# A change to a kernel

A Trainium2 kernel in raw Bass. Each change is traced through the code before it is run; then its result is given, and at the end why.

## The inputs

From the reference program:

~~~python
D_MODEL = 1024
BATCH = 1
SEQ = 1024
DEPTH = 2
F32 = jnp.float32
EPS = 1e-6
Q_BLOCK = 128
ROPE_THETA = 500000.0
ROT_FRACTION = 4
SSD_HEADS = 4
SSD_HEAD_DIM = 64
SSD_D_INNER = SSD_HEADS * SSD_HEAD_DIM
SSD_GROUPS = 2
SSD_STATE = 128
SSD_CONV = 4
SSD_CONV_DIM = SSD_D_INNER + 2 * SSD_GROUPS * SSD_STATE
SSD_CHUNK = 128
DSA_HEADS = 4
DSA_HEAD_DIM = 64
IDX_HEADS = 8
IDX_DIM = 64
IDX_TOPK_MAX = 256
MLA_HEADS = 4
MLA_Q_RANK = 256
MLA_KV_RANK = 128
MLA_NOPE = 64
MLA_ROPE = 32
MLA_V = 64
FOX_HEADS = 4
FOX_HEAD_DIM = 64
FOX_FORGET_BIAS_INIT = 2.0
MIX_WIDTH = SSD_D_INNER + DSA_HEADS * DSA_HEAD_DIM + MLA_HEADS * MLA_V + FOX_HEADS * FOX_HEAD_DIM
IN_COLS = sum(IN_SPLITS)
MOE_GROUPS = 4
MOE_EXPERTS_PER_GROUP = 8
MOE_EXPERTS = MOE_GROUPS * MOE_EXPERTS_PER_GROUP
MOE_TOPK = 2
MOE_FF = 256
MOE_BLOCK = 128
kernel_name = 'hybrid_ssd_dsa_mla_fox_hmoe'
~~~

The reference program's inputs, by name, type and shape:

~~~text
x: float32 [1, 1024, 1024]
positions: int32 [1, 1024]
norm_mix: float32 [2, 1024]
w_in: float32 [2, 1024, 3184]
ssd_conv_w: float32 [2, 4, 768]
ssd_conv_b: float32 [2, 768]
ssd_dt_bias: float32 [2, 4]
ssd_a_log: float32 [2, 4]
ssd_d: float32 [2, 4]
ssd_norm: float32 [2, 256]
mla_q_norm: float32 [2, 256]
mla_w_uq: float32 [2, 256, 384]
mla_kv_norm: float32 [2, 128]
mla_w_ukv: float32 [2, 128, 512]
fox_f_bias: float32 [2, 4]
w_out: float32 [2, 1024, 1024]
norm_ffn: float32 [2, 1024]
router_group_w: float32 [2, 1024, 4]
router_group_b: float32 [2, 4]
router_expert_w: float32 [2, 1024, 32]
router_expert_b: float32 [2, 32]
expert_w_gate: float32 [2, 32, 1024, 256]
expert_w_up: float32 [2, 32, 1024, 256]
expert_w_down: float32 [2, 32, 256, 1024]
final_norm: float32 [1024]
~~~

## The kernel

This version passes the check below. Parts that the changes do not touch are left out, as marked.

~~~python
from contextlib import ExitStack
import numpy as np
import concourse.bass as bass
from concourse import mybir
F32 = mybir.dt.float32
I32 = mybir.dt.int32
BF16 = mybir.dt.bfloat16
F16 = mybir.dt.float16
ALU = mybir.AluOpType
ACT = mybir.ActivationFunctionType
AX_X = mybir.AxisListType.X
P = 128
# ... lines 13 to 15 left out
T = SEQ // P
K = D // P
HALF = 512
NH, HD = 4, 64
# ... lines 20 to 26 left out
EXPERTS = GROUPS * PER_GROUP
# ... lines 28 to 33 left out
QUAD_UNITS = 3
QUAD_SINGLES = QUAD_UNITS - 1
UNITS = QUADS * QUAD_UNITS
BLOCKS = UNITS + OVER
SLOT_ROWS = BLOCKS + 1
# ... lines 39 to 49 left out
        self.eng, self.sem, self.n = eng, sem, 0
# ... lines 51 to 56 left out
def trunk(nc, x_in, positions, norm_mix, w_in, conv_w, conv_b, dt_bias, a_log, ssd_d, ssd_norm,
# ... lines 58 to 61 left out
    with ctx:
# ... lines 63 to 68 left out
        G = sb("group_arena", [P, 17024])
# ... lines 70 to 72 left out
        before = sb("before", [P, P], BF16)
        ones_h = sb("ones_h", [P, P], BF16)
# ... lines 75 to 97 left out
        bits = sb("bits", [P, 31], I32)
        tok = sb("tok", [P, T])
        def g(off, *shape, dt=F32, parts=P):
            n = int(np.prod(shape))
            v = G[0:parts, off:off + n]
            if dt is not F32:
                v = v.bitcast(dt)
            if len(shape) == 2:
                v = v.rearrange("p (a b) -> p a b", a=shape[0])
            if len(shape) == 3:
                v = v.rearrange("p (a b c) -> p a b c", a=shape[0], b=shape[1])
            return v
        PS = [ctx.enter_context(nc.psum_tensor(f"bank{i}", [P, 2 * HALF], F32)) for i in range(4)]
        def bank(i):
            return PS[i // 2][:, (i % 2) * HALF:(i % 2 + 1) * HALF]
        layer_sems = []
        def sem(name):
            s = ctx.enter_context(nc.semaphore(name))
            layer_sems.append(s)
            return s
# ... lines 118 to 144 left out
        vec_chain = sem("vec_chain")
# ... lines 146 to 151 left out
        v2p = sem("vec_to_pe")
        p2v = sem("pe_to_vec")
# ... lines 154 to 183 left out
        o_taken = sem("o_taken")
        roped = sem("roped")
        fox_logs = sem("fox_logs")
        f_sums_in = sem("f_sums_in")
        fox_rows = sem("fox_rows")
        fox_rows_out = sem("fox_rows_out")
        fox_rows_in = sem("fox_rows_in")
        out_ready = sem("out_ready")
        out_taken = sem("out_taken")
        mla_w = sem("mla_w")
# ... lines 194 to 199 stand in the diff
        order_ready = sem("order_ready")
        xg_in = [sem(f"xg_in{i}") for i in range(QUAD_UNITS)]
        g_in = [sem(f"g_in{i}") for i in range(NW)]
        gu_in = [sem(f"gu_in{i}") for i in range(NW)]
        dn_in = [sem(f"dn_in{i}") for i in range(NW)]
        x_turned_lo = sem("x_turned_lo")
        x_turned = sem("x_turned")
        x_lo = sem("x_lo")
        x_hi = sem("x_hi")
        gu_done = sem("gu_done")
        g_done = sem("g_done")
        gate_done = sem("gate_done")
# ... lines 212 to 229 left out
        def wait_later(eng, s, value):
            if not (isinstance(value, int) and value == 0):
# ... lines 232 to 311 left out
        at, junk_at = 8640, 10944
        for t in NARROW:
            flipped[t] = g(at, (t + 1) * P)
            junk[t] = g(junk_at, (t + 1) * P // 2, dt=BF16)
            at += (t + 1) * P
# ... lines 317 to 320 left out
        pick_sign = g(8640, SEQ).bitcast(F16).rearrange("p (a n) -> p a n", a=2)
        pick_tie, pick_rank = g(9664, SEQ // 2).bitcast(F16), g(9664 + SEQ // 2, SEQ // 2).bitcast(F16)
# ... lines 323 to 325 left out
        hit_i = g(4272, T - 2, dt=I32)
# ... lines 327 to 358 left out
        pos_i = g(0, T, dt=I32)
        posf = g(8, T)
        one_i = g(16, 31, dt=I32)
        ang_n = g(64, T, 24)
        KINDS = {
            "dsa": dict(q=lambda h, t: qTd[:, h // 2, t * P:(t + 1) * P],
                        k=lambda h, a, b: (kTd, kTd_odd)[h % 2][:, a:b],
                        v=lambda h, b: vD[:, b, :], at=ATT_DSA, out=2),
            "mla": dict(q=lambda h, t: qTm[0:DQ, h, t * P:(t + 1) * P], k=lambda h, a, b: kTm[0:DQ, h, a:b],
                        v=lambda h, b: vM[:, b, h, :], at=ATT_MLA, out=4),
            "fox": dict(q=lambda h, t: qA[0:66, h, t * P:(t + 1) * P], k=lambda h, a, b: kA[0:66, h, a:b],
                        v=lambda h, b: fox_v[b // 4][:, b % 4, h, :], at=ATT_FOX, out=6),
# ... lines 371 to 385 left out
        def stats(tile, h, n, field):
            at = NH * (tile % 2) + h
            return st_[:, at:at + n, field]
# ... lines 389 to 392 left out
        O2 = g(1088, T, EXPERTS)
        M12 = g(1344, T * EXPERTS // 2, dt=BF16).rearrange("p (t e) -> p t e", t=T)
        rank = g(1600, T, EXPERTS)
        base = g(1856, EXPERTS)
        obase = g(1888, EXPERTS)
        cnt = g(1920, EXPERTS)
        sm = g(1952, 16, T)
        cande = g(2080, T, EXPERTS)
        cande2 = g(2336, T, EXPERTS)
        wts = g(16600, 2, T)
        dest_i = g(16616, 2, T, dt=I32)
        idx_i = g(16640, SLOT_ROWS, dt=I32)
        normed = g(4096, T, D)
        row_hot = g(12288, T * P, dt=F16).rearrange("p (k n t) -> p k n t", k=2, n=P)
        row_of_slot = g(13312, T * P // 2, dt=F16).rearrange("p (n t) -> p n t", n=P)
        blk_of_slot = g(13824, T * SLOT_ROWS // 2, dt=F16).rearrange("p (n t) -> p n t", n=SLOT_ROWS)
        blk_hot = g(14336, T * SLOT_ROWS, dt=F16).rearrange("p (k n t) -> p k n t", k=2, n=SLOT_ROWS)
        slot_at = g(15104, 2 * T, dt=F16).rearrange("p (a b) -> p a b", a=2)
        slot_at_i = g(15136, 2, 2 * T, dt=I32)
        more_i = g(15168, EXPERTS, dt=I32)
        iota_low = g(15200, EXPERTS)
        tok_h = g(15264, T // 2, dt=F16)
        key_bias = g(15296, EXPERTS)
        minus_h = g(15328, P // 2, dt=BF16)
        expert_h = g(15392, P // 2, dt=BF16)
        key_row = g(15456, EXPERTS, parts=EXPERTS)
        key_junk = g(15488, EXPERTS, parts=EXPERTS)
        key_col, rank_col, base_tmp, base_col, low_col = (g(15520 + i, 1, parts=EXPERTS) for i in range(5))
# ... lines 421 to 433 stand in the diff
        sg = g(13312, QUAD_UNITS, FF)
        av = g(14080, QUAD_UNITS, FF)
        aT = g(14848, QUAD_UNITS * 2, P).rearrange("p (s k) n -> p s k n", s=QUAD_UNITS)
        UNIT_W = ((0,), (1,), (2, 3))
        def gu_half(s, half):
            return bank((2, 3, 5)[(2 * s + half) % 3])[:, 0:FF]
        def unit_block(q, i):
            return QUAD_SINGLES * q + i if i < QUAD_SINGLES else SINGLES + q
        back = [(g(0, T // 2, D)[:, t, :] if t < T // 2 else g(12288, T // 2, D)[:, t - T // 2, :], YT[:, t, :])
                for t in range(T)]
        @block.sync
        def _(sp):
# ... lines 446 to 459 left out
            sp.dma_start(ys_dram[UNITS * P:, :].rearrange("(a p) d -> p a d", p=P),
                         YT[:, 0:1, :].to_broadcast([P, SLOT_ROWS - UNITS, D])).then_inc(setup_dma2, 16)
            layer_end(sp, -1)
            with sp.Fori(0, DEPTH) as l:
                def load_chunk(c):
                    if c >= 2:
                        sp.wait_ge(w_used, c - 1)
                    at = 0
                    spans = CHUNKS[c][0] if c < OUT_CHUNK else [((c - OUT_CHUNK) * HALF, (c - OUT_CHUNK + 1) * HALF)]
                    src = w_in if c < OUT_CHUNK else w_out
                    for a, b in spans:
                        sp.dma_start(WR[:, c % 2, :, at:at + b - a],
                                     src[l, :, a:b].rearrange("(k p) n -> p k n", p=P)).then_inc(w_loaded[c % 2], 16)
                        at += b - a
# ... lines 474 to 487 left out
                for i, (c, use, part, last_use) in enumerate(later):
# ... lines 489 to 492 left out
                    elif name == "foxv":
# ... lines 494 to 544 left out
                def chosen_expert(rank):
                    return sp.value_load(order_i[0:1, bass.ds(rank, 1)], min_val=0, max_val=EXPERTS - 1)
# ... lines 547 to 550 left out
                for s in range(2):
                    sp.wait_ge(xg_in[s], 16)
                load_gu(first_pair[1], 3)
                load_dn(first_pair[1], 3)
                def store_y(u, block, s):
                    sp.wait_ge(y_lo, u + 1)
                    settled(sp, y_hi, u + 1)
                    sp.dma_start(ys_dram[bass.ds(block * P, P), :], yb[:, s, :]).then_inc(y_out[s], 16)
                with sp.Fori(0, QUADS - 1) as quad:
                    for i, ws in enumerate(UNIT_W):
                        u = quad * QUAD_UNITS + i
                        next_ranks = [quad * 2 + (2 + w) if i < QUAD_SINGLES else quad * 2 + (SINGLES + w) for w in ws]
# ... lines 563 to 574 left out
                with sp.Fori(0, OVER) as j:
                    with sp.If(n_over > j):
                        u = j + UNITS
                        which = sp.value_load(over_i[0:1, bass.ds(j + 1, 1)], min_val=0, max_val=EXPERTS - 1)
# ... lines 579 to 596 left out
        def _(pool):
# ... lines 598 to 607 left out
            chain(pool.memset(ones_h[:, :], 1.0))
            chain(pool.affine_select(out=before[:, :], in_=ones_h[:, :], compare_op=ALU.is_gt, fill=0.0,
# ... lines 610 to 625 left out
            with pool.Fori(0, DEPTH) as l:
# ... lines 627 to 630 left out
                for b in range(30, -1, -1):
                    chain(pool.tensor_tensor(cand.bitcast(I32), cur.bitcast(I32), bits[:, b:b + 1], ALU.add))
                    pool.tensor_scalar(trial_bias[:, t:t + 1], cand, -SIGN_SCALE, None, ALU.mult).then_inc(trial_ready, 1)
                    pool.wait_ge(trial_counted, 31 - b)
                    chain(pool.tensor_scalar(hit, count, limit, cand, ALU.is_ge, ALU.mult))
                    chain(pool.tensor_scalar(cur, cur, hit, None, ALU.max))
                    if b == 12:
                        pool.wait_ge(lg_taken, len(IDX_UNITS))
                        chain(pool.memset(kTd_odd[0:HD, :], 0.0))
                    if b == 9:
                        chain(pool.tensor_copy(kTd_odd[HD:2 * HD, :], kTd[HD:2 * HD, :]))
                    if b == 6:
                        pool.memset(kTd[HD:2 * HD, :], 0.0).then_inc(keys_split, 1)
# ... lines 644 to 658 stand in the diff
                    with pool.If(n_over > j):
                        u = j + UNITS
                        pool.wait_ge(x_turned, u)
                        pool.tensor_copy(idx_cur, idx_i[:, bass.ds(u, 1)]).then_inc(over_idx, 1)
                        settled(pool, over_idx, j + 1)
                        pool.indirect_dma_start(
                            out=xg[:, 0, :], out_offset=None, in_=h2_dram,
                            in_offset=bass.IndirectOffsetOnAxis(ap=idx_cur, axis=0)).then_inc(xg_in[0], 16)
                        settled(pool, y_out[0], (j + (QUADS + 1)) * 16)
                for s in range(QUAD_UNITS):
                    pool.wait_ge(y_out[s], 16 * QUADS)
                for t in range(T):
                    for k in range(2):
                        pool.indirect_dma_start(
                            out=back[t][k], out_offset=None, in_=ys_dram,
                            in_offset=bass.IndirectOffsetOnAxis(ap=dest_i[:, k, t:t + 1], axis=0)
# ... lines 675 to 681 left out
        def _(pe):
            tr = Ring()
            def turn(pieces, wait=None):
# ... lines 685 to 687 left out
                for col, rows, src in pieces:
                    last = pe.transpose(bank(4 + r % 2)[0:rows, col:col + src.shape[0]], src,
# ... lines 690 to 692 left out
            def use_product(out, c, use, part, steps=range(K)):
                kind, _, at, width = use
                for k in steps:
                    w = WR[:, c % 2, k, at:at + width]
# ... lines 697 to 720 left out
            with pe.Fori(0, DEPTH) as l:
# ... lines 722 to 728 left out
                def project(chunks, before=lambda n: None):
                    for c, use, part, last_use in list(uses(chunks))[proj.n if chunks == SSD_CHUNKS else 0:]:
                        before(proj.n)
# ... lines 732 to 739 left out
                def attend(*kinds, extra=None):
                    p, pT, _ = KINDS[kinds[0]]["at"]
# ... lines 742 to 777 left out
                    def pair_values(both):
# ... lines 779 to 786 left out
                        for b in range(t + 1):
                            for i, (u, of_unit, h) in enumerate(both):
                                at = (of_unit * (t + 1) + b) * P
                                pe.matmul(O[i * HD:(i + 1) * HD, pair * P:(pair + 1) * P], KINDS[kind]["v"](h, b),
                                          pT[:, u % 2, at:at + P], start=(b == 0), stop=(b == t))
# ... lines 792 to 844 left out
                pe.wait_ge(v2p, 1)
                dt_a_all = dt_a.rearrange("p c h -> p (c h)")
                pe.matmul(bank(0)[:, 0:T * NH], up_to[:, :], dt_a_all, start=True, stop=True)
                pe.matmul(bank(0)[:, T * NH:2 * T * NH], ones[:, :], dt_a_all, start=True, stop=True).then_inc(p2v, 1)
                pe.wait_ge(silu_done, 1)
                def chunk_rows(c):
# ... lines 851 to 854 left out
                    for h in range(NH):
                        at = ssd_dd[c % 2][:, h * P:(h + 1) * P]
                        pe.matmul(at, dt_a[:, c, h:h + 1].to_broadcast([P, P]), up_to[:, :], start=True, stop=False)
                        m = pe.matmul(at, ident_h[:, :], masks_h[:, 1, :], start=False, stop=True)
# ... lines 859 to 899 left out
                def outputs_read(n):
# ... lines 901 to 907 left out
                    if n == first + 4:
                        pe.wait_ge(setup_dma2, 16)
                        pe.wait_ge(v2p, 2)
# ... lines 911 to 963 left out
                pe.wait_ge(v2p, 3)
# ... lines 965 to 1003 left out
                def route_tile(t):
# ... lines 1005 to 1009 left out
                        m = pe.matmul(bank(6)[:, t * 36:(t + 1) * 36], HT[:, k, t * P:(t + 1) * P], rw[:, k, :],
                                      start=(k == 0), stop=(k == K - 1))
                    if any(t == b - 1 for _, b in ROUTED):
                        m.then_inc(p2v, 1)
                for t in range(T):
                    out_product(t, 0)
                    if t >= 1:
                        turn_tile(t - 1)
                    out_product(t, 1)
                    if t >= 1:
# ... lines 1020 to 1025 stand in the diff
                        pe.matmul(X[:, a * EXPERTS:b * EXPERTS], before[:, :], M12[:, a:b, :].rearrange("p t e -> p (t e)"),
                                  start=(a == 0), stop=False)
                    for t in range(a, b):
                        for c, d in ((t + 1, b), (b, T)) if t == 0 else ((t + 1, T),):
                            if d > c:
                                for X in (bank(1), bank(7)):
                                    pe.matmul(X[:, c * EXPERTS:d * EXPERTS].rearrange("p (t e) -> p t e", t=d - c), ones_h[:, :],
                                              M12[:, t:t + 1, :].to_broadcast([P, d - c, EXPERTS]), start=False, stop=False)
                        pe.matmul(bank(4)[:, 0:EXPERTS], ones_h[:, :], M12[:, t, :], start=(t == 0), stop=False)
                        m = pe.matmul(bank(3)[:, 0:EXPERTS], ones_h[:, :], M12[:, t, :], start=(t == 0), stop=(t == T - 1))
                    return m
                def places():
                    row = ones_h[0:EXPERTS, :]
                    pe.matmul(bank(0)[:, 0:EXPERTS], expert_h[0:EXPERTS, :], at_rank, start=True, stop=True)
                    pe.matmul(bank(0)[:, EXPERTS:2 * EXPERTS], row, low_diag, start=True, stop=False)
                    pe.matmul(bank(0)[:, EXPERTS:2 * EXPERTS], minus_h[0:EXPERTS, :], base_diag, start=False, stop=True)
                    pe.matmul(bank(4)[:, 0:EXPERTS], row, low_diag, start=False, stop=True)
                    for X, diag in ((bank(1), low_diag), (bank(7), base_diag)):
                        m = pe.matmul(X[:, 0:T * EXPERTS].rearrange("p (t e) -> p t e", t=T), row,
                                      diag.unsqueeze(1).to_broadcast([EXPERTS, T, EXPERTS]), start=False, stop=True)
                    return m
                def keep_busy(n):
                    for _ in range(n):
# ... lines 1049 to 1068 stand in the diff
                    for k in range(4):
                        m = pe.transpose(bank(0)[:, k * P:(k + 1) * P], xg[:, s, k:D:K], ident[:, :])
                    m.then_inc(x_turned_lo, 1)
                def turn_x_hi(u, s):
                    wait_later(pe, x_hi, u)
                    for k in range(4):
                        m = pe.transpose(bank(1)[:, k * P:(k + 1) * P], xg[:, s, 4 + k:D:K], ident[:, :])
                    m.then_inc(x_turned, 1)
                def rows_of(ws, i):
                    return slice(0, P) if len(ws) == 1 else slice(i * HALF_P, (i + 1) * HALF_P)
                def gate_up(u, ws, s, n):
                    pe.wait_ge(x_lo, u + 1)
                    pe.wait_ge(x_hi, u + 1)
                    for half, (loaded, done) in enumerate(((g_in, g_done), (gu_in, gu_done))):
                        for w in ws:
                            pe.wait_ge(loaded[w], 16 * n)
                        for k in range(K):
                            for i, w in enumerate(ws):
                                rows = rows_of(ws, i)
# ... lines 1088 to 1093 stand in the diff
                    for k in range(2):
                        m = pe.transpose(bank(4)[:, k * P:(k + 1) * P], av[:, s, k:FF:2], ident[:, :])
                    m.then_inc(a_turned, 1)
                def down(u, ws, s, n):
                    pe.wait_ge(a_taken, u + 1)
                    for w in ws:
                        pe.wait_ge(dn_in[w], 16 * n)
                    wait_later(pe, y_lo, u)
                    wait_later(pe, y_hi, u)
                    for h in range(2):
                        for k in range(2):
                            for i, w in enumerate(ws):
                                rows = rows_of(ws, i)
                                m = pe.matmul(bank(6 + h)[rows, :], aT[:, s, k, rows], Wd[w][:, k, h * HALF:(h + 1) * HALF],
# ... lines 1108 to 1113 stand in the diff
                    for i, ws in enumerate(UNIT_W):
                        u, nx, before_ = q * QUAD_UNITS + i, (i + 1) % QUAD_UNITS, (i - 1) % QUAD_UNITS
                        gate_up(u, ws, i, q + 1)
                        finish = not (first and i == 0)
                        if finish:
                            turn_a(u - 1, before_)
                        if not (last and i == QUAD_UNITS - 1):
                            turn_x_lo(u + 1, nx, q + 1 if nx else q + 2)
                            turn_x_hi(u + 1, nx)
                        if finish:
                            down(u - 1, UNIT_W[before_], before_, q + 1 if i else q)
# ... lines 1125 to 1148 left out
        def _(act):
# ... lines 1150 to 1161 left out
            def copy_to(dst, rows=P, width=HALF, scale=None):
                def put(b):
                    src = b[0:rows, 0:width]
                    if len(dst.shape) == 3:
                        src = src.rearrange("p (a b) -> p a b", a=dst.shape[1])
                    if scale is None:
                        return act.activation(dst, src, ACT.Copy)
                    return act.activation(dst, src, ACT.Copy, scale=scale)
# ... lines 1170 to 1190 left out
            with act.Fori(0, DEPTH) as l:
# ... lines 1192 to 1200 left out
                def attend(*kinds, extra=None):
                    p, pT, spread = KINDS[kinds[0]]["at"]
# ... lines 1203 to 1210 left out
                    def spread_sums(tile):
                        act.wait_ge(o_ready, tile + 1)
                        act.activation(spread[:, tile % 2, :], bank(6 + tile % 2)[:, 256:512], ACT.Copy).then_inc(sums_spread, 1)
# ... lines 1214 to 1237 left out
                def put_ssd(b, name, part):
                    hs = slice(part * HALF, (part + 1) * HALF)
                    if name == "z":
                        act.activation(z[:, part, :], b[:, 0:256], ACT.Silu)
                        return act.activation(dt_rows[:, part, :], b[:, 256:260], ACT.Copy)
                    return act.activation(raw[:, name[1], 3 + part * HALF:3 + (part + 1) * HALF], b, ACT.Copy)
# ... lines 1244 to 1269 left out
                def put_filling(i):
                    n = proj.next()
                    act.wait_ge(proj_ready, n + 1)
                    act.activation(rowC[:, i, :], ssd_proj[:, 0:456], ACT.Copy).then_inc(proj_taken, 1)
# ... lines 1274 to 1292 left out
                def put_dsa(b, name, part):
                    return act.activation(rowI[:, part, :], b, ACT.Copy)
# ... lines 1295 to 1313 left out
                def relu_unit(u):
                    _, _, c0, c1 = IDX_UNITS[u]
                    n = lg.next()
                    at, w = (n % 2) * HALF, c1 - c0
# ... lines 1318 to 1320 left out
                    act.activation(rel[:, :, at:at + w], PS[n % 2][:, :].rearrange("p (i c) -> p i c", i=2)[:, :, 0:w],
# ... lines 1322 to 1337 left out
                def put_later(i):
# ... lines 1339 to 1345 left out
                    if name == "mla":
                        width = 416
                        act.activation(f_rows[:, part, :], later_bank(n)[:, 416:420], ACT.Copy)
                    act.activation(stage[:, i % 4, 0:width], later_bank(n)[:, 0:width], ACT.Copy,
# ... lines 1350 to 1373 left out
                def put_forget_sums(b):
                    return act.activation(f_sums.rearrange("p (h t) -> p t h", h=NH),
                                          b[:, 0:T * NH].rearrange("p (t h) -> p t h", t=T), ACT.Copy)
# ... lines 1377 to 1383 left out
                def gates_and_squares(t, h):
# ... lines 1385 to 1393 left out
                    if (t, h) == (4, 2):
                        take(copy_to(forget_rows[:, 0, :], rows=T * NH, width=P))
# ... lines 1396 to 1418 left out
                def take_q_k(t):
                    take(copy_to(qTm[0:DQ, :, t * P:(t + 1) * P], rows=DQ, scale=DQ ** -0.5))
                    take(copy_to(kTm[0:DQ, :, t * P:(t + 1) * P], rows=DQ))
                for t in range(T):
# ... lines 1423 to 1426 left out
                    act.activation(q_rows[:, t % 2, :], proj_bank(n)[:, 0:NH * DQ], ACT.Copy).then_inc(proj_taken, 1)
# ... lines 1428 to 1430 left out
                    chain(act.activation(k_rows[t % 2].rearrange("p (h w) -> p h w", h=NH)[:, :, 0:NOPE],
                                         kv[:, :, 0:NOPE], ACT.Copy))
                    act.activation(vM[:, t, :, :], kv[:, :, NOPE:], ACT.Copy).then_inc(proj_taken, 1)
# ... lines 1434 to 1446 left out
                chain(act.activation(msk[:, :, 0:GROUPS], msk[:, :, 0:GROUPS], ACT.Exp))
                chain(act.activation(sm[:, 5, :], sm[:, 5, :], ACT.Exp))
                act.sem_inc(a2v, 1)
                def take_x(u, s):
                    act.wait_ge(x_turned_lo, u + 1)
                    act.activation(xgT[:, s, 0:4, :], bank(0).rearrange("p (k n) -> p k n", k=4), ACT.Copy).then_inc(x_lo, 1)
                def gate(u, s):
                    act.wait_ge(g_done, u + 1)
                    act.activation(sg[:, s, :], gu_half(s, 0), ACT.Silu).then_inc(gate_done, 1)
                def take_y(u, s, n):
                    act.wait_ge(dn_done, u + 1)
# ... lines 1458 to 1463 stand in the diff
                        gate(u, i)
                        if not (last and i == QUAD_UNITS - 1):
                            take_x(u + 1, nx)
                        if not (first and i == 0):
                            take_y(u - 1, before_, q if i else q - 1)
                quad_of(0, first=True)
                quad_of(1)
                with act.Fori(2, QUADS - 1) as quad:
                    quad_of(quad)
                quad_of(QUADS - 1, last=True)
                take_y(UNITS - 1, QUAD_UNITS - 1, QUADS - 1)
                act.wait_ge(idx_ready, 2)
                n_over = act.value_load(over_i[0:1, 0:1], min_val=0, max_val=OVER)
                with act.Fori(0, OVER) as j:
                    with act.If(n_over > j):
                        take_x(j + UNITS, 0)
# ... lines 1480 to 1490 left out
        def _(dve):
# ... lines 1492 to 1524 left out
            def copy_to(dst, rows=P, width=HALF, scale=None):
                def put(b):
                    src = b[0:rows, 0:width]
# ... lines 1528 to 1553 left out
            with dve.Fori(0, DEPTH) as l:
# ... lines 1555 to 1569 left out
                def attend(*kinds, extra=None):
                    p, pT, spread = KINDS[kinds[0]]["at"]
# ... lines 1572 to 1636 left out
                dve.sem_inc(v2p, 1)
                barrier(dve, PHASE["ssd_proj"])
                dve.wait_ge(p2v, 1)
# ... lines 1640 to 1701 left out
                dve.sem_inc(v2p, 1)
# ... lines 1703 to 1722 left out
                def score(u):
                    t, pair, c0, c1 = IDX_UNITS[u]
                    n = lg.next()
                    at, w = (n % 2) * HALF, c1 - c0
                    s = scores[:, S_OFF[t] + c0:S_OFF[t] + c1]
                    dve.wait_ge(rel_ready, n + 1)
                    for i in range(2):
                        j = 2 * pair + i
                        if j == 0:
                            ins = dve.tensor_scalar(s, rel[:, i, at:at + w], wI[:, t, j:j + 1], None, ALU.mult)
                        else:
                            if i == 0:
                                dve.wait_ge(rel_taken, n)
                            ins = dve.scalar_tensor_tensor(s, rel[:, i, at:at + w], wI[:, t, j:j + 1], s, ALU.mult, ALU.add)
# ... lines 1737 to 1764 left out
                def search_flip(t):
                    cols = slice(t - 2, t - 1)
                    want, cur = thr[:, 2, cols], thr[:, 3, cols]
                    chain(dve.memset(cur.bitcast(I32), 0))
# ... lines 1769 to 1776 left out
                def take_trial(cols):
                    count, want, cur, cand = (thr[:, i, cols] for i in (0, 2, 3, 4))
                    chain(dve.tensor_tensor(hit_i[:, cols], count, want, ALU.is_ge))
                    chain(dve.copy_predicated(cur.bitcast(I32), hit_i[:, cols], cand.bitcast(I32)))
                def search_bit(b):
                    cols, wide = slice(0, T - 3), slice(T - 5, T - 3)
                    cur, cand = thr[:, 3, cols], thr[:, 4, cols]
                    chain(dve.tensor_tensor(cand.bitcast(I32), cur.bitcast(I32), bits[:, b:b + 1].to_broadcast([P, T - 3]),
# ... lines 1785 to 1790 left out
                def wide_end():
# ... lines 1792 to 1795 left out
                    chain(dve.tensor_tensor(cand.bitcast(I32), cur.bitcast(I32), bits[:, 0:1].to_broadcast([P, 3]), ALU.add))
# ... lines 1797 to 1815 left out
                def pick(t, part):
# ... lines 1817 to 1819 left out
                    if part == 0:
                        dve.wait_ge(signs_ready, t - 1)
                        chain(dve.tensor_scalar(tie, sgn, 0.0, None, ALU.is_equal))
# ... lines 1823 to 1833 left out
                def pick_and_norm(t, h):
# ... lines 1835 to 1848 left out
                    if (t, h) == (4, 2):
                        rows_turn = tr.n
                        take(copy_to(forget_rows[:, 0, :], rows=T * NH, width=P))
# ... lines 1852 to 1878 left out
                dve.sem_inc(v2p, 1)
# ... lines 1880 to 1885 left out
                def take_q_k(t):
                    take(copy_to(qTm[0:DQ, :, t * P:(t + 1) * P], rows=DQ, scale=DQ ** -0.5))
                    take(copy_to(kTm[0:DQ, :, t * P:(t + 1) * P], rows=DQ))
# ... lines 1889 to 1892 left out
                    kv = k_rows[t % 2].rearrange("p (h w) -> p h w", h=NH)[:, :, NOPE:]
                    chain(dve.tensor_copy(kv, rope_keys[:, t:t + 1, :].to_broadcast([P, NH, ROPE_D])))
                    dve.sem_inc(roped, 1)
                    if t >= 1:
                        take_q_k(t - 1)
                take_q_k(T - 1)
                barrier(dve, PHASE["mla_proj"])
                attend("mla", "fox")
                barrier(dve, PHASE["fox"])
                chain(dve.tensor_scalar(iota_low, iota_e, -1000.0, None, ALU.add))
                chain(dve.tensor_scalar(key_bias, iota_e, -1.0, float(EXPERTS - 1), ALU.mult, ALU.add))
# ... lines 1904 to 1909 stand in the diff
                chain(dve.tensor_copy(blk_of_slot, iota[:, 0:SLOT_ROWS].unsqueeze(2).to_broadcast([P, SLOT_ROWS, T])))
                gm, gi, gp, m1, m2, w2, i1, i2, d1, d2, t8 = (sm[:, i, :] for i in (0, 1, 2, 3, 4, 5, 6, 7, 8, 9, 10))
                def choose(i):
                    a, b = ROUTED[i]
                    n = b - a
                    dve.wait_ge(p2v, 2 + i)
                    chain(dve.tensor_tensor(RL[:, a:b, :], bank(6)[:, a * 36:b * 36].rearrange("p (t e) -> p t e", t=n),
                                            rbias[:, :].unsqueeze(1).to_broadcast([P, n, 36]), ALU.add))
                    gl, el = RL[:, a:b, 0:GROUPS], RL[:, a:b, GROUPS:]
                    tmp, other = cande[:, a:b, :], cande2[:, a:b, :]
                    def first_max(vals, w, m, idx, onehot, tmp):
                        chain(dve.tensor_reduce(m, vals, AX_X, ALU.max))
                        chain(dve.tensor_tensor(tmp, vals, m.unsqueeze(2).to_broadcast([P, n, w]), ALU.is_equal))
# ... lines 1923 to 1925 left out
                        chain(dve.tensor_tensor(onehot, iota_low[:, 0:w].unsqueeze(1).to_broadcast([P, n, w]),
                                                idx.unsqueeze(2).to_broadcast([P, n, w]), ALU.is_equal))
# ... lines 1928 to 1935 left out
                    chain(dve.tensor_tensor(M12[:, a:b, :], O1[:, a:b, :], O2[:, a:b, :], ALU.add))
                    if i >= 1:
                        dve.sem_inc(v2p, 1)
# ... lines 1939 to 1944 left out
                for t in range(T):
                    add_product(t, 0)
                    if t >= 1:
                        take_tile(t - 1)
                    add_product(t, 1)
                    norm_tile(t, 3 * T + t + 1, t + 1)
                    for i, (_, b) in enumerate(ROUTED[:-1]):
                        if t == b:
                            choose(i)
                take_tile(T - 1)
                choose(len(ROUTED) - 1)
                chain(dve.tensor_tensor(msk[:, :, 0:GROUPS], RL[:, :, 0:GROUPS], gm.unsqueeze(2).to_broadcast([P, T, GROUPS]),
# ... lines 1957 to 1962 stand in the diff
                chain(dve.scalar_tensor_tensor(key_junk, key_row, 1.0, ident[0:EXPERTS, 0:EXPERTS], ALU.mult, ALU.mult,
                                               accum_out=key_col))
                chain(dve.tensor_scalar(key_junk, key_row, key_col, 0.0, ALU.is_gt, ALU.add, accum_out=rank_col))
                chain(dve.tensor_scalar(base_tmp, rank_col, float(HALF_P), float(SINGLES * HALF_P), ALU.mult, ALU.add))
                chain(dve.scalar_tensor_tensor(base_col, rank_col, float(P), base_tmp, ALU.mult, ALU.min))
                chain(dve.tensor_scalar(low_col, rank_col, float(SINGLES), float(HALF_P), ALU.is_ge, ALU.mult))
                chain(dve.tensor_scalar(base_diag, ident_h[0:EXPERTS, 0:EXPERTS], base_col, None, ALU.mult))
# ... lines 1970 to 1975 stand in the diff
                to_low = bank(0)[:, EXPERTS:2 * EXPERTS]
                raised = bank(4)[:, 0:EXPERTS]
                past_cap = bank(1)[:, 0:T * EXPERTS].rearrange("p (t e) -> p t e", t=T)
                placed = bank(7)[:, 0:T * EXPERTS].rearrange("p (t e) -> p t e", t=T)
                FIRST_OVER = UNITS - 1
                chain(dve.tensor_scalar(more_i, raised, 1.0, -1.0, ALU.max, ALU.add))
                chain(dve.tensor_scalar(more_i, more_i, int(np.log2(P)), None, ALU.logical_shift_right))
                chain(dve.tensor_copy(base[:, :], more_i))
                chain(dve.tensor_tensor_scan(obase[:, :], ones[:, 0:EXPERTS], base[:, :], float(FIRST_OVER), ALU.mult, ALU.add))
                chain(dve.tensor_tensor(base[:, :], obase[:, :], base[:, :], ALU.subtract))
                chain(dve.scalar_tensor_tensor(base[:, :], base[:, :], float(P), to_low, ALU.mult, ALU.add))
# ... lines 1987 to 1992 stand in the diff
                chain(dve.tensor_reduce(sm[:, 8:10, :], chosen_at, AX_X, ALU.add))
                chain(dve.tensor_copy(dest_i[:, :, :], sm[:, 8:10, :]))
                at_i = dest_i.rearrange("p k t -> p (k t)")
                chain(dve.tensor_scalar(slot_at_i[:, 0, :], at_i, P - 1, None, ALU.bitwise_and))
                chain(dve.tensor_scalar(slot_at_i[:, 1, :], at_i, int(np.log2(P)), None, ALU.logical_shift_right))
                chain(dve.tensor_copy(slot_at, slot_at_i))
                for k in range(2):
                    ks = slice(k * T, (k + 1) * T)
                    chain(dve.tensor_tensor(blk_hot[:, k, :, :], blk_of_slot, slot_at[:, 1:2, ks].to_broadcast([P, SLOT_ROWS, T]),
                                            ALU.is_equal))
                    chain(dve.tensor_tensor(blk_hot[:, k, :, :], blk_hot[:, k, :, :],
                                            tok_h.unsqueeze(1).to_broadcast([P, SLOT_ROWS, T]), ALU.mult))
                    chain(dve.tensor_tensor(row_hot[:, k, :, :], row_of_slot, slot_at[:, 0:1, ks].to_broadcast([P, P, T]),
# ... lines 2006 to 2012 stand in the diff
                chain(dve.tensor_tensor(past, obase[:, :].unsqueeze(1).to_broadcast([P, OVER, EXPERTS]),
                                        iota[:, FIRST_OVER:FIRST_OVER + OVER].unsqueeze(2).to_broadcast([P, OVER, EXPERTS]), ALU.is_le))
                chain(dve.tensor_reduce(over_f[:, 1:OVER + 1], past, AX_X, ALU.add))
                chain(dve.tensor_scalar(over_f[:, :], over_f[:, :], float(EXPERTS - 1), None, ALU.min))
                chain(dve.tensor_copy(over_i[:, :], over_f[:, :]))
                dve.sem_inc(idx_ready, 1)
                dve.wait_ge(a2v, 5)
                chain(dve.tensor_reduce(gp, msk[:, :, 0:GROUPS], AX_X, ALU.add))
                chain(dve.tensor_scalar(t8, w2, 1.0, None, ALU.add))
                chain(dve.tensor_tensor(gp, gp, t8, ALU.mult))
                chain(dve.reciprocal(wts[:, 0, :], gp))
                chain(dve.tensor_tensor(wts[:, 1, :], wts[:, 0, :], w2, ALU.mult))
                def take_x(u, s):
                    dve.wait_ge(x_turned, u + 1)
                    dve.tensor_copy(xgT[:, s, 4:8, :], bank(1).rearrange("p (k n) -> p k n", k=4)).then_inc(x_hi, 1)
                def gated(u, s):
                    dve.wait_ge(gate_done, u + 1)
                    dve.wait_ge(gu_done, u + 1)
                    dve.tensor_tensor(av[:, s, :], sg[:, s, :], gu_half(s, 1), ALU.mult).then_inc(act_done, 1)
                def take_a(u, s):
                    dve.wait_ge(a_turned, u + 1)
                    dve.tensor_copy(aT[:, s, :, :], bank(4)[:, 0:2 * P].rearrange("p (k n) -> p k n", k=2)).then_inc(a_taken, 1)
                def take_y(u, s, n):
# ... lines 2036 to 2042 stand in the diff
                        if not (first and i == 0):
                            take_a(u - 1, before_)
                        gated(u, i)
                        if not (last and i == QUAD_UNITS - 1):
                            take_x(u + 1, nx)
                        if not (first and i == 0):
                            take_y(u - 1, before_, q if i else q - 1)
                quad_of(0, first=True)
                quad_of(1)
                with dve.Fori(2, QUADS - 1) as quad:
# ... lines 2053 to 2057 left out
                with dve.Fori(0, OVER) as j:
                    with dve.If(n_over > j):
                        take_x(j + UNITS, 0)
# ... lines 2061 to 2081 left out
def kernel(**inputs):
# ... lines 2083 to 2092 left out
    ys = nc.dram_tensor("expert_rows", (SLOT_ROWS * P, D), F32, kind="Internal").ap()
# ... lines 2094 to 2101 left out
~~~

## The check

Each version is built for the chip and then run in the instruction-level simulator with its race detector on. The run must end, and the outputs must be finite and agree with the reference within bounds. A version can fail by a data race, a semaphore race, a deadlock, NaN or inf, wrong values, a read of memory that it has not written, or a refusal by the build. The simulator fills memory that was never written with NaN and refuses most reads of bytes that still belong to an earlier tile.

## Change 1, to the kernel above

~~~diff
--- before.py
+++ after.py
@@ -194,6 +194,11 @@
         router_w = sem("router_w")
         h2_out = sem("h2_out")
         idx_ready = sem("idx_ready")
+        early_counted = sem("early_counted")
+        early_hot_set = sem("early_hot_set")
+        early_placed = sem("early_placed")
+        early_idx = sem("early_idx")
+        places_read = sem("places_read")
         over_idx = sem("over_idx")
         tile_mean = sem("tile_mean")
         tile_root = sem("tile_root")
@@ -421,13 +426,20 @@
         base_diag, low_diag, at_rank = (g(15528 + 16 * i, EXPERTS // 2, dt=BF16, parts=EXPERTS) for i in range(3))
         order_i = g(16760, EXPERTS, dt=I32)
         ROUTED = ((0, 4), (4, 6), (6, T))
-        WAIT_CHOICE, WAIT_ORDER, WAIT_TABLES, WAIT_ROWS = 14, 9, 24, 28
+        WAIT_CHOICE, WAIT_EARLY, WAIT_ORDER, WAIT_ROWS = 14, 4, 7, 16
         Wgu = [buf.rearrange("p a b -> p (a b)").rearrange("p (g k n) -> p g k n", g=2, k=K)
                for buf in (WR[:, 0, :, :], WR[:, 1, :, :], HT[:, 0:4, :], HT[:, 4:8, :])]
         Wd = [YT[:, 2 * i:2 * i + 2, :] for i in range(NW)]
         over_f = g(16700, OVER + 1)
         over_i = g(16720, OVER + 1, dt=I32)
         idx_cur = g(16740, 1, dt=I32)
+        early_i = g(16744, QUAD_SINGLES, dt=I32)
+        early_key = g(16748, T * QUAD_SINGLES // 2, dt=F16).rearrange("p (e t) -> p e t", e=QUAD_SINGLES)
+        early_hot = g(2592, T * P, dt=F16).rearrange("p (e n t) -> p e n t", e=QUAD_SINGLES, n=P)
+        far_h = g(3616, T, dt=BF16)
+        EARLY_FAR = 1000.0
+        def early_bank(e):
+            return bank((6, 2)[e])
         xg = g(4096, QUAD_UNITS, D)
         xgT = g(7168, QUAD_UNITS * K, P).rearrange("p (s k) n -> p s k n", s=QUAD_UNITS)
         yb = g(10240, QUAD_UNITS, D)
@@ -644,15 +656,19 @@
                         pool.wait_ge(keys_split, 1)
                 pool.sem_inc(search_done, 1)
                 pool.wait_ge(h2_out, 16 * T)
-                pool.wait_ge(idx_ready, 1)
                 for u in range(UNITS):
                     s = u % QUAD_UNITS
                     at = unit_block(u // QUAD_UNITS, s)
+                    if u < QUAD_SINGLES:
+                        pool.wait_ge(early_idx, u + 1)
+                    elif u == QUAD_SINGLES:
+                        pool.wait_ge(idx_ready, 1)
                     if u >= QUAD_UNITS:
                         pool.wait_ge(x_turned, u - QUAD_UNITS + 1)
+                    rows = early_i[:, u:u + 1] if u < QUAD_SINGLES else idx_i[:, at:at + 1]
                     pool.indirect_dma_start(
                         out=xg[:, s, :], out_offset=None, in_=h2_dram,
-                        in_offset=bass.IndirectOffsetOnAxis(ap=idx_i[:, at:at + 1], axis=0)).then_inc(xg_in[s], 16)
+                        in_offset=bass.IndirectOffsetOnAxis(ap=rows, axis=0)).then_inc(xg_in[s], 16)
                 pool.wait_ge(idx_ready, 2)
                 n_over = pool.value_load(over_i[0:1, 0:1], min_val=0, max_val=OVER)
                 with pool.Fori(0, OVER) as j:
@@ -1020,6 +1036,23 @@
                         route_tile(t - 1)
                 turn_tile(T - 1)
                 route_tile(T - 1)
+                early = bank(2)[:, 0:QUAD_SINGLES * T]
+                def early_ranks(a, b):
+                    n, w = b - a, QUAD_SINGLES
+                    if a == 0:
+                        pe.matmul(early, ones_h[0:EXPERTS, :], far_h[0:EXPERTS, :], start=True, stop=False)
+                    m = pe.matmul(early[:, a * w:b * w].rearrange("p (t e) -> p t e", t=n), before[:, :], M12[:, a:b, 0:w],
+                                  start=False, stop=False)
+                    for t in range(a, min(b, T - 1)):
+                        m = pe.matmul(early[:, (t + 1) * w:].rearrange("p (t e) -> p t e", t=T - 1 - t), ones_h[:, :],
+                                      M12[:, t:t + 1, 0:w].to_broadcast([P, T - 1 - t, w]), start=False, stop=t == T - 2)
+                    return m
+                def early_place(e):
+                    pe.wait_ge(early_hot_set, e + 1)
+                    for t in range(T):
+                        m = pe.matmul(early_bank(e)[:, 0:1], early_hot[:, e, :, t], tok_h[:, t:t + 1],
+                                      start=(t == 0), stop=(t == T - 1))
+                    m.then_inc(early_placed, 1)
                 def ranks(a, b):
                     n = b - a
                     for X in (bank(1), bank(7)):
@@ -1049,20 +1082,25 @@
                         pe.matmul(bank(5)[:, :], ident_h[:, :], ident_h[:, :].unsqueeze(1).to_broadcast([P, HALF // P, P]),
                                   start=True, stop=True)
                 pe.wait_ge(v2p, 4)
+                early_ranks(0, ROUTED[-1][0])
                 ranks(0, ROUTED[-1][0])
                 keep_busy(WAIT_CHOICE)
                 pe.wait_ge(v2p, 5)
+                early_ranks(ROUTED[-1][0], T).then_inc(early_counted, 1)
                 ranks(ROUTED[-1][0], T).then_inc(p2v, 1)
+                keep_busy(WAIT_EARLY)
+                for e in range(QUAD_SINGLES):
+                    early_place(e)
                 keep_busy(WAIT_ORDER)
                 pe.wait_ge(v2p, 6)
                 places().then_inc(p2v, 1)
-                keep_busy(WAIT_TABLES)
-                for k in range(2):
-                    pe.wait_ge(v2p, 7 + k)
-                    for t in range(T):
-                        m = pe.matmul(bank(2)[:, 0:SLOT_ROWS], row_hot[:, k, :, t], blk_hot[:, k, :, t],
-                                      start=(k == 0 and t == 0), stop=(k == 1 and t == T - 1))
-                m.then_inc(p2v, 1)
+                def all_places():
+                    for k in range(2):
+                        pe.wait_ge(v2p, 7 + k)
+                        for t in range(T):
+                            m = pe.matmul(bank(6)[:, 0:SLOT_ROWS], row_hot[:, k, :, t], blk_hot[:, k, :, t],
+                                          start=(k == 0 and t == 0), stop=(k == 1 and t == T - 1))
+                    m.then_inc(p2v, 1)
                 def turn_x_lo(u, s, n):
                     pe.wait_ge(xg_in[s], n * 16)
                     wait_later(pe, x_lo, u)
@@ -1088,6 +1126,8 @@
                                 m = pe.matmul(gu_half(s, half)[rows, :], xgT[:, s, k, rows], Wgu[w][:, half, k, :],
                                               start=(k == 0), stop=(k == K - 1))
                         m.then_inc(done, 1)
+                        if isinstance(u, int) and u == 0 and half == 0:
+                            all_places()
                 def turn_a(u, s):
                     pe.wait_ge(act_done, u + 1)
                     wait_later(pe, a_taken, u)
@@ -1108,6 +1148,7 @@
                                               start=(k == 0), stop=(k == 1))
                     m.then_inc(dn_done, 1)
                 keep_busy(WAIT_ROWS)
+                pe.wait_ge(places_read, 1)
                 turn_x_lo(0, 0, 1)
                 turn_x_hi(0, 0)
                 def quad_of(q, first=False, last=False):
@@ -1458,6 +1499,8 @@
                     wait_later(act, y_out[s], n * 16)
                     act.activation(yb[:, s, 0:HALF], bank(6), ACT.Copy).then_inc(y_lo, 1)
                 take_x(0, 0)
+                act.wait_ge(x_turned, 1)
+                act.activation(xgT[:, 0, 4:8, :], bank(1).rearrange("p (k n) -> p k n", k=4), ACT.Copy).then_inc(x_hi, 1)
                 def quad_of(q, first=False, last=False):
                     for i in range(QUAD_UNITS):
                         u, nx, before_ = q * QUAD_UNITS + i, (i + 1) % QUAD_UNITS, (i - 1) % QUAD_UNITS
@@ -1904,6 +1947,7 @@
                 for e in range(QUAD_SINGLES):
                     chain(dve.memset(key_bias[:, e:e + 1], float(2 ** (17 - e))))
                 chain(dve.memset(minus_h, -1.0))
+                chain(dve.memset(far_h, EARLY_FAR / EXPERTS))
                 chain(dve.tensor_copy(expert_h, tok[:, 0:1].to_broadcast([P, P])))
                 chain(dve.tensor_copy(tok_h, tok[:, :]))
                 chain(dve.tensor_copy(row_of_slot, iota[:, :].unsqueeze(2).to_broadcast([P, P, T])))
@@ -1957,6 +2001,18 @@
                                         ALU.subtract))
                 chain(dve.tensor_tensor(w2, m2, m1, ALU.subtract))
                 dve.sem_inc(v2a, 1)
+                dve.wait_ge(early_counted, 1)
+                chain(dve.scalar_tensor_tensor(early_key.rearrange("p e t -> p t e"), M12[:, :, 0:QUAD_SINGLES], -EARLY_FAR,
+                                               bank(2)[:, 0:QUAD_SINGLES * T].rearrange("p (t e) -> p t e", t=T),
+                                               ALU.mult, ALU.add))
+                for e in range(QUAD_SINGLES):
+                    chain(dve.tensor_tensor(early_hot[:, e, :, :], row_of_slot,
+                                            early_key[:, e:e + 1, :].to_broadcast([P, P, T]), ALU.is_equal))
+                    dve.sem_inc(early_hot_set, 1)
+                def early_rows(e):
+                    dve.wait_ge(early_placed, e + 1)
+                    dve.tensor_copy(early_i[:, e:e + 1], early_bank(e)[:, 0:1]).then_inc(early_idx, 1)
+                early_rows(0)
                 dve.wait_ge(p2v, 5)
                 held = bank(3)[0:EXPERTS, 0:EXPERTS]
                 chain(dve.scalar_tensor_tensor(key_row, held, float(EXPERTS), key_bias[0:EXPERTS, :], ALU.mult, ALU.add))
@@ -1970,6 +2026,7 @@
                 chain(dve.tensor_scalar(low_diag, ident_h[0:EXPERTS, 0:EXPERTS], low_col, None, ALU.mult))
                 chain(dve.tensor_scalar(at_rank, iota_e[0:EXPERTS, :], rank_col, None, ALU.is_equal))
                 dve.sem_inc(v2p, 1)
+                early_rows(1)
                 dve.wait_ge(p2v, 6)
                 chain(dve.tensor_copy(order_i, bank(0)[:, 0:EXPERTS]))
                 dve.sem_inc(order_ready, 1)
@@ -1987,6 +2044,7 @@
                 chain(dve.scalar_tensor_tensor(cande[:, :, :], past_cap, float(P), base[:, :].unsqueeze(1).to_broadcast([P, T, EXPERTS]),
                                                ALU.is_ge, ALU.mult))
                 chain(dve.tensor_tensor(rank[:, :, :], cande[:, :, :], placed, ALU.add))
+                dve.sem_inc(places_read, 1)
                 chosen_at = g(2080, 2 * T * EXPERTS).rearrange("p (k t e) -> p k t e", k=2, t=T)
                 chain(dve.tensor_tensor(chosen_at, g(832, 2 * T * EXPERTS).rearrange("p (k t e) -> p k t e", k=2, t=T),
                                         rank[:, :, :].unsqueeze(1).to_broadcast([P, 2, T, EXPERTS]), ALU.mult))
@@ -2006,7 +2064,7 @@
                                             ALU.is_equal))
                     dve.sem_inc(v2p, 1)
                 dve.wait_ge(p2v, 7)
-                chain(dve.tensor_copy(idx_i, bank(2)[:, 0:SLOT_ROWS]))
+                chain(dve.tensor_copy(idx_i, bank(6)[:, 0:SLOT_ROWS]))
                 dve.sem_inc(idx_ready, 1)
                 chain(dve.tensor_scalar(over_f[:, 0:1], obase[:, EXPERTS - 1:EXPERTS], float(-FIRST_OVER), None, ALU.add))
                 past = g(12288, OVER, EXPERTS)
@@ -2036,7 +2094,6 @@
                     dve.wait_ge(dn_done, u + 1)
                     wait_later(dve, y_out[s], n * 16)
                     dve.tensor_copy(yb[:, s, HALF:], bank(7)).then_inc(y_hi, 1)
-                take_x(0, 0)
                 def quad_of(q, first=False, last=False):
                     for i in range(QUAD_UNITS):
                         u, nx, before_ = q * QUAD_UNITS + i, (i + 1) % QUAD_UNITS, (i - 1) % QUAD_UNITS
~~~

### Trace

1. Hunks in order.
- Five semaphores are added: `early_counted`, `early_hot_set`, `early_placed`, `early_idx`, `places_read`.
- Busy counts change. New arena views: `early_i` (16744), `early_key` (16748), `early_hot` (2592), `far_h` (3616). `early_bank` gives banks 6 and 2.
- Pool: gathers 0 and 1 use `early_i` after `early_idx`; gather 2 waits `idx_ready` 1.
- PE: adds `early_ranks` (bank 2) and `early_place` (banks 6, 2). The place matmuls become `all_places`, in bank 6, called inside `gate_up` for u = 0 after half 0. `places_read` is awaited before the first turn.
- ACT: takes the high half of unit 0's x (bank 1).
- DVE: sets `far_h`, builds `early_key` and `early_hot`, copies `early_rows`, increments `places_read`, reads bank 6 for `idx_i`, loses `take_x(0, 0)`.

2. Views. `early_i` covers words 16744-16745, `early_key` 8 words 16748-16755, and `order_i` starts at 16760. `early_hot` is 1024 words, 2592-3615, holding 2048 fp16 values = 2·128·8. `far_h` is 8 words, 3616-3623, giving 16 bf16 columns, which equals `QUAD_SINGLES * T`. `cande2` ends at 2592 and `xg` starts at 4096. `back` covers 0-4095 only after all `y_out` waits. These views do not meet the printed neighbours.

3. Is the early rank right? 1000/32 = 31.25 is exact in bf16; 32 rows sum to 1000. The first matmul has `start=True` over all 16 columns, so later ones accumulate. Tile t adds its own `before` product, and its count goes to tiles t+1..7: t=0 to 14 columns, t=3 to 8, t=6 to columns 14-15; t=7 adds none. The key is rank for a chosen token and 1000+rank otherwise, at most 2023, exact in fp16. Only ranks 0-127 match `row_of_slot`. `stop` falls only on the last columns, and the Trainium skill's PSUM page says `last_mm` has no observable effect. This closes.

4. Do experts 0 and 1 own units 0 and 1? `key_bias` holds 2^17 and 2^16. Other keys are at most 1024·32+31 = 32799, and 131072 > 65536+32768. The ranks are therefore 0 and 1, and `unit_block(0, i)` is i. Empty slots sum to 0. The early indices name the same rows.

5. Bank 2 and bank 6 reuse. Router logits in bank 6 are read before `M12` for the last tiles, which precedes v2p 5. `early_place(0)` follows `early_hot_set` 1. `early_place(1)` overwrites bank 2 after `early_hot_set` 2, and `early_key` was read from bank 2 before either increment. Half 0 of unit 0 writes bank 2 after `places_read`, which DVE raises after `early_rows(1)`. `all_places` writes bank 6 after v2p 7, which follows `early_rows(0)` on DVE's FIFO. `down(0)` writes bank 6 after `a_taken` 1, and DVE's `take_a` follows its `idx_i` copy. These orders hold.

6. Banks 0, 1, 4 and 7. `to_low`, `raised`, `past_cap` and `placed` are all read at or before the chained line `chain(dve.tensor_tensor(rank[:, :, :], cande[:, :, :], placed, ALU.add))`; then `dve.sem_inc(places_read, 1)`. PE awaits it before `turn_x_lo(0, 0, 1)`. This closes for PSUM.

7. Is there a cycle? PE blocks in `all_places` on v2p 7 and 8. DVE reaches both with no wait on a unit result. Pool gathers units 0 and 1 from `early_idx`, then waits for `idx_ready` 1, which DVE raises after p2v 7. ACT supplies x_lo 1 and x_hi 1 for unit 0, and DVE's first `take_x` becomes unit 1, raising x_hi to 2. PE turns unit 1 only after both halves of unit 0. No cycle appears; the SP lines that load `g_in` are left out.

8. Which SBUF bytes do unit stages now write earlier? Formerly x of unit 0 needed a gather after `idx_ready` 1, so every unit stage came after both `row_hot` builds. That protection has gone for unit 0. The views are:
- `row_of_slot = g(13312, T * P // 2, dt=F16)`: words 13312-13823.
- `sg = g(13312, QUAD_UNITS, FF)`: with FF=256, `sg[:, 0, :]` is words 13312-13567.
The first 256 words of `row_of_slot` are exactly `sg` slot 0.

9. Who writes `sg[:, 0, :]`, and after what? ACT runs `take_x(0, 0)`, the added x_hi activation, then `quad_of(0, first=True)`, whose first call at i=0 is `gate(0, 0)`: `act.wait_ge(g_done, u + 1)` and `act.activation(sg[:, s, :], gu_half(s, 0), ACT.Silu)`. It needs `g_done` = 1. PE raises that by `m.then_inc(done, 1)` at the end of half 0, and only afterwards calls `all_places()`. The v2p 7 and 8 waits come behind the increment, so they do not hold the gate back.

10. Who still reads `row_of_slot`? After `places_read`, DVE computes `chosen_at`, `dest_i`, `slot_at_i`, `slot_at`, then for k=0 and k=1 `chain(dve.tensor_tensor(row_hot[:, k, :, :], row_of_slot, slot_at[:, 0:1, ks]...`. Both reads come before v2p 7 and 8 respectively.

11. Does anything else order these reads before the gate? The chain to the ACT write is: `places_read` 1 → PE turns → x_lo 1, x_hi 1 → half 0 matmuls with `g_in[0]` 16 → `g_done` 1 → ACT. Of the other gather inputs, `early_idx` 1 precedes the `row_hot` reads as well, and `h2_out` waits for none of them. `order_ready`, raised before `places_read`, is the printed point at which the expert order becomes available. ACT's last printed exchange with DVE before this is `a2v`, signalled by ACT to DVE and carrying no order back. No printed wait ties `g_done` 1 to v2p 7 or 8. ACT's write of 13312-13567 and DVE's read of the same words are unordered. If the gate wins, Silu values replace fp16 slot numbers and the one-hot rows are spoiled.

12. Remaining overlaps. `av[:, 0, :]` is 14080-14335, over `blk_of_slot`, but DVE writes it itself after finishing the tables. It also waits for `gu_done` 1, which PE raises after `all_places`. `aT` from 14848 overlaps `blk_hot` and comes after `act_done`, so after the place matmuls. `yb` slot 2 covers 12288-13311 over `row_hot`, written for unit 2 much later. `xgT` and `xg` cover old `normed` words, whose turns precede `early_placed` on PE. Only `sg` slot 0 is exposed.

13. The finding on the printed lines is an unordered ACT write against DVE reads of `row_of_slot`. It exists on every pass through the layer, independent of data. Wrong indices could follow on some schedules, but the race detector should meet the unordered pair first. The omitted SP loads are one place another order could come from. The forecast is a data race.

Verdict before the run: it fails with a data race (chance of passing: 7 in 100).

### Result

The version failed with a data race.

~~~text
RaceCondition: Single-core race (core 0)
WRITE(group_arena) without proper synchronization with prior op READ(group_arena) which is DVE instruction #1122, but this WRITE is only synchronized with DVE instructions through #1110.
Prior Instruction I-9762 : DVE TensorTensor wait:S[vec_chain]>=722 out=[dt.float16@group_arena_set+25600:[[34048, 128], [1, 1024]]] in=[dt.float16@group_arena_set+26624:[[34048, 128], [1, 1024]], dt.float16@group_arena_set+30216:[[34048, 128], [0, 128], [1, 8]]] op=AluOpType.is_equal  update:S[vec_chain]++1
Current Instruction I-7030 : ACT Activation wait:S[g_done]>=1 out=[dt.float32@group_arena_set+13312:[[17024, 128], [1, 256]]] in=[dt.float32@bank1_set:[[1024, 128], [1, 256]], 0, 1, 0] func=ActivationFunctionType.Silu  update:S[gate_done]++1
~~~

## Trying a fix

Steps 8 to 11 found this. I-7030 is `gate(0, 0)` writing `sg` slot 0 at word 13312. I-9762 is the k=1 `row_hot` build: fp16 offset 26624 is word 13312 of `row_of_slot`. The gate must follow v2p 8.

~~~diff
--- before.py
+++ after.py
@@ -1502,4 +1502,5 @@
                 act.wait_ge(x_turned, 1)
                 act.activation(xgT[:, 0, 4:8, :], bank(1).rearrange("p (k n) -> p k n", k=4), ACT.Copy).then_inc(x_hi, 1)
+                act.wait_ge(v2p, 8)
                 def quad_of(q, first=False, last=False):
                     for i in range(QUAD_UNITS):
~~~

DVE raises v2p 8 after the chained k=1 read, so ACT's gate now follows both reads of `row_of_slot`. ACT has already given x_lo 1 and x_hi 1, and DVE needs nothing from the gate to reach 8, so no cycle forms. The early gathers, turns and half 0 stay. The risks are a left-out rule on which engines may wait on v2p, and a later fault that the race hid; both look small. Chance of passing: 87 in 100.

The patched version passed the check.

The run confirms that waiting for v2p 8 orders the pair and makes no deadlock in the simulator; the patched version was not run on a chip. The patch cures the fault. It gives up the overlap of `gate(0, 0)` with DVE's remaining table work, while the early gathers, turns and half 0 stay. Moving the `row_of_slot` view clear of `sg` slot 0 is another place to mend and could keep that overlap.

## Why change 1 failed

A write over a buffer must be ordered after its last read. The Trainium skill's architecture page says that the engines run in parallel and calls unsynced access to the same memory a real hazard.

The old kernel has the same overlap of views. There the gather of unit 0 waited for `idx_ready` 1, which follows both compares.

A chip could build wrong indices if ACT wins (not run).

The trace in hindsight. The forecast was right. Steps 8 to 11 decided it.

Step 12 is false twice. The printed layout bounds `SLOT_ROWS`. Experts number 32 and each quad takes 4, so `UNITS` is 24. `over_f` at 16700, `over_i` at 16720 and `idx_cur` at 16740 leave `OVER + 1` at most 20, so `SLOT_ROWS` is at most 44.
- "over `blk_of_slot`": that view ends by word 13999, below `av` slot 0 at 14080.
- "`aT` from 14848 overlaps `blk_hot`": that view ends by word 14687.

Neither changes the finding.

The failing result settles that no omitted line, the SP loads included, orders the pair. Step 7 rested partly on those loads. The passing run of the patched version shows no deadlock in the simulator.

To carry over. When a change lets a pipeline's first stage start before a table-building phase ends, intersect every buffer that stage writes with the tables still being read. Then check that each write is ordered after the last read, for example by a wait in the writing engine or by one on the chain that releases the write. A wait that an engine reaches only after it has given the releasing increment does not hold the write back.
